# FFN seven-product path: an ACT-paced gap between two products of one PSUM bank, plus a column offset for the last output-weight chunk

A Trainium2 kernel in Tile, reviewed for correctness before it was run.

## The reference

~~~python
import jax, jax.numpy as jnp
from jax import lax
import numpy as np
D_MODEL = 1024
BATCH = 1
SEQ = 512
DEPTH = 2
N_EVEN = (DEPTH + 1) // 2
N_ODD = DEPTH // 2
D_FF = 2816
RMS_EPS = 1e-6
ROPE_THETA = 10000.0
GLA_HEADS = 4
GLA_DK = 64
GLA_DV = 128
GLA_GATE_RANK = 16
GLA_GATE_TAU = 16.0
GLA_CHUNK = 64
POOL_WINDOWS = (2, 4, 8, 16)
POOL_GROUPS = 4
POOL_GROUP_DIM = 128
POOL_DIM = POOL_GROUPS * POOL_GROUP_DIM
ATT_HEADS = 8
ATT_KV_HEADS = 2
ATT_HEAD_DIM = 128
IDX_HEADS = 4
IDX_DIM = 64
TOPK_MAX = 256
Q_BLOCK = 128
EVEN_SIZES = (GLA_HEADS * GLA_DK, GLA_HEADS * GLA_DK, GLA_HEADS * GLA_DV, GLA_HEADS * GLA_DV, GLA_GATE_RANK, POOL_DIM)
EVEN_IN = sum(EVEN_SIZES)
EVEN_SPLITS = tuple(int(s) for s in np.cumsum(EVEN_SIZES)[:-1])
EVEN_MIX = GLA_HEADS * GLA_DV + POOL_DIM
ODD_SIZES = (ATT_HEADS * ATT_HEAD_DIM, ATT_KV_HEADS * ATT_HEAD_DIM, ATT_KV_HEADS * ATT_HEAD_DIM, IDX_HEADS * IDX_DIM, IDX_DIM, IDX_HEADS)
ODD_IN = sum(ODD_SIZES)
ODD_SPLITS = tuple(int(s) for s in np.cumsum(ODD_SIZES)[:-1])
ODD_MIX = ATT_HEADS * ATT_HEAD_DIM
kernel_name = "hybrid_gla_pool_dsa_macaron"
def rms_norm(x, g):
    xf = x.astype(jnp.float32)
    y = xf * lax.rsqrt(jnp.mean(xf * xf, axis=-1, keepdims=True) + RMS_EPS)
    return (y * g.astype(jnp.float32)).astype(x.dtype)
def swiglu(x, wi, wo):
    gate, up = jnp.split(x @ wi, 2, axis=-1)
    return (jax.nn.silu(gate) * up) @ wo
def rope(x, positions):
    d = x.shape[-1]
    inv = ROPE_THETA ** (-jnp.arange(0, d, 2, dtype=jnp.float32) / d)
    ang = positions.astype(jnp.float32)[..., None] * inv
    cos = jnp.cos(ang)[:, :, None, :]
    sin = jnp.sin(ang)[:, :, None, :]
    xf = x.astype(jnp.float32)
    x1, x2 = jnp.split(xf, 2, axis=-1)
    out = jnp.concatenate([x1 * cos - x2 * sin, x2 * cos + x1 * sin], axis=-1)
    return out.astype(x.dtype)
def gla_chunked(q, k, v, log_a):
    B, S, H, DK = q.shape
    DV = v.shape[-1]
    C = GLA_CHUNK
    n = S // C
    def to_chunks(t):
        return t.astype(jnp.float32).reshape(B, n, C, H, t.shape[-1]).transpose(1, 0, 3, 2, 4)
    qc = to_chunks(q.astype(jnp.float32) * (DK ** -0.5))
    kc, vc, ac = to_chunks(k), to_chunks(v), to_chunks(log_a)
    causal = jnp.tril(jnp.ones((C, C), dtype=bool))[:, :, None]
    def step(state, inp):
        qb, kb, vb, ab = inp
        b = jnp.cumsum(ab, axis=2)
        inter = jnp.einsum('bhcd,bhde->bhce', qb * jnp.exp(b), state)
        rel = jnp.where(causal, b[:, :, :, None, :] - b[:, :, None, :, :], -jnp.inf)
        scores = jnp.einsum('bhid,bhjd,bhijd->bhij', qb, kb, jnp.exp(rel))
        intra = jnp.einsum('bhij,bhje->bhie', scores, vb)
        b_last = b[:, :, -1, :]
        k_dec = kb * jnp.exp(b_last[:, :, None, :] - b)
        state = jnp.exp(b_last)[..., None] * state + jnp.einsum('bhcd,bhce->bhde', k_dec, vb)
        return state, inter + intra
    s0 = jnp.zeros((B, H, DK, DV), jnp.float32)
    _, out = lax.scan(step, s0, (qc, kc, vc, ac))
    return out.transpose(1, 0, 3, 2, 4).reshape(B, S, H, DV)
def multiscale_pool(u):
    B, S, _ = u.shape
    ug = u.astype(jnp.float32).reshape(B, S, POOL_GROUPS, POOL_GROUP_DIM)
    csum = jnp.cumsum(ug, axis=1)
    t = jnp.arange(1, S + 1, dtype=jnp.float32)
    outs = []
    for g, w in enumerate(POOL_WINDOWS):
        c = csum[:, :, g]
        c_prev = jnp.pad(c, ((0, 0), (w, 0), (0, 0)))[:, :S]
        count = jnp.minimum(t, float(w))[None, :, None]
        outs.append((c - c_prev) / count - ug[:, :, g])
    return jnp.stack(outs, axis=2)
def gla_pool_mixer(hn, w_in, gate_w, gate_b, out_norm, pool_w, pool_scale, w_out):
    B, S, _ = hn.shape
    proj = hn @ w_in
    q, k, v, g, a_lr, u = jnp.split(proj, EVEN_SPLITS, axis=-1)
    log_a = jax.nn.log_sigmoid((a_lr @ gate_w + gate_b).astype(jnp.float32)) / GLA_GATE_TAU
    o = gla_chunked(q.reshape(B, S, GLA_HEADS, GLA_DK), k.reshape(B, S, GLA_HEADS, GLA_DK),
                    v.reshape(B, S, GLA_HEADS, GLA_DV), log_a.reshape(B, S, GLA_HEADS, GLA_DK))
    o = rms_norm(o, out_norm.reshape(GLA_HEADS, GLA_DV)).reshape(B, S, GLA_HEADS * GLA_DV)
    o = (o * jax.nn.silu(g.astype(jnp.float32))).astype(hn.dtype)
    p = multiscale_pool(u)
    p = jnp.einsum('bsgc,gcd->bsgd', p, pool_w.astype(jnp.float32)).reshape(B, S, POOL_DIM)
    p = (p * pool_scale.astype(jnp.float32)).astype(hn.dtype)
    return jnp.concatenate([o, p], axis=-1) @ w_out
def dsa_attention(q, k, v, qi, ki, wi):
    B, S, H, Dh = q.shape
    G = k.shape[2]
    R = H // G
    top_k = min(TOPK_MAX, S // 4)
    n_blocks = S // Q_BLOCK
    idx_scale = (IDX_DIM ** -0.5) * (IDX_HEADS ** -0.5)
    key_pos = jnp.arange(S)
    ki_f = ki.astype(jnp.float32)
    def block(i):
        start = i * Q_BLOCK
        qb = lax.dynamic_slice_in_dim(q, start, Q_BLOCK, axis=1).reshape(B, Q_BLOCK, G, R, Dh)
        qib = lax.dynamic_slice_in_dim(qi, start, Q_BLOCK, axis=1).astype(jnp.float32)
        wib = lax.dynamic_slice_in_dim(wi, start, Q_BLOCK, axis=1).astype(jnp.float32)
        q_pos = start + jnp.arange(Q_BLOCK)
        logits = jax.nn.relu(jnp.einsum('bthd,bsd->bths', qib, ki_f))
        iscore = jnp.einsum('bth,bths->bts', wib, logits) * idx_scale
        admissible = key_pos[None, :] <= q_pos[:, None]
        iscore = jnp.where(admissible[None], iscore, -jnp.inf)
        _, sel = lax.top_k(iscore, top_k)
        valid = sel <= q_pos[None, :, None]
        k_sel = jax.vmap(lambda a, ix: a[ix])(k, sel)
        v_sel = jax.vmap(lambda a, ix: a[ix])(v, sel)
        s = jnp.einsum('btgrd,btkgd->btgrk', qb.astype(jnp.float32), k_sel.astype(jnp.float32)) * (Dh ** -0.5)
        s = jnp.where(valid[:, :, None, None, :], s, -jnp.inf)
        p = jax.nn.softmax(s, axis=-1)
        o = jnp.einsum('btgrk,btkgd->btgrd', p, v_sel.astype(jnp.float32))
        return o.reshape(B, Q_BLOCK, H * Dh).astype(q.dtype)
    out = lax.map(block, jnp.arange(n_blocks))
    return out.transpose(1, 0, 2, 3).reshape(B, S, H * Dh)
def dsa_mixer(hn, positions, w_in, w_out):
    B, S, _ = hn.shape
    proj = hn @ w_in
    q, k, v, qi, ki, wi = jnp.split(proj, ODD_SPLITS, axis=-1)
    q = rope(q.reshape(B, S, ATT_HEADS, ATT_HEAD_DIM), positions)
    k = rope(k.reshape(B, S, ATT_KV_HEADS, ATT_HEAD_DIM), positions)
    v = v.reshape(B, S, ATT_KV_HEADS, ATT_HEAD_DIM)
    qi = rope(qi.reshape(B, S, IDX_HEADS, IDX_DIM), positions)
    ki = rope(ki.reshape(B, S, 1, IDX_DIM), positions)[:, :, 0]
    o = dsa_attention(q, k, v, qi, ki, wi)
    return o @ w_out
def setup_inputs(seed: int = 0) -> dict:
    key = jax.random.key(seed)
    ks = jax.random.split(key, 20)
    f32 = jnp.float32
    def nrm(k, shape, scale):
        return jax.random.normal(k, shape, f32) * scale
    def gain(k, shape):
        return 1.0 + 0.02 * jax.random.normal(k, shape, f32)
    x = jax.random.normal(ks[0], (BATCH, SEQ, D_MODEL), f32)
    positions = jnp.broadcast_to(jnp.arange(SEQ, dtype=jnp.int32)[None, :], (BATCH, SEQ)).astype(jnp.int32)
    return {
        "x": x,
        "positions": positions,
        "ffn1_norm": gain(ks[1], (DEPTH, D_MODEL)),
        "ffn1_wi": nrm(ks[2], (DEPTH, D_MODEL, 2 * D_FF), D_MODEL ** -0.5),
        "ffn1_wo": nrm(ks[3], (DEPTH, D_FF, D_MODEL), D_FF ** -0.5),
        "mix_norm": gain(ks[4], (DEPTH, D_MODEL)),
        "ffn2_norm": gain(ks[5], (DEPTH, D_MODEL)),
        "ffn2_wi": nrm(ks[6], (DEPTH, D_MODEL, 2 * D_FF), D_MODEL ** -0.5),
        "ffn2_wo": nrm(ks[7], (DEPTH, D_FF, D_MODEL), D_FF ** -0.5),
        "even_w_in": nrm(ks[8], (N_EVEN, D_MODEL, EVEN_IN), D_MODEL ** -0.5),
        "gla_gate_w": nrm(ks[9], (N_EVEN, GLA_GATE_RANK, GLA_HEADS * GLA_DK), GLA_GATE_RANK ** -0.5),
        "gla_gate_b": nrm(ks[10], (N_EVEN, GLA_HEADS * GLA_DK), 0.1),
        "gla_out_norm": gain(ks[11], (N_EVEN, GLA_HEADS * GLA_DV)),
        "pool_w": nrm(ks[12], (N_EVEN, POOL_GROUPS, POOL_GROUP_DIM, POOL_GROUP_DIM), POOL_GROUP_DIM ** -0.5),
        "pool_scale": gain(ks[13], (N_EVEN, POOL_DIM)),
        "even_w_out": nrm(ks[14], (N_EVEN, EVEN_MIX, D_MODEL), EVEN_MIX ** -0.5),
        "odd_w_in": nrm(ks[15], (N_ODD, D_MODEL, ODD_IN), D_MODEL ** -0.5),
        "odd_w_out": nrm(ks[16], (N_ODD, ODD_MIX, D_MODEL), ODD_MIX ** -0.5),
        "final_norm": gain(ks[17], (D_MODEL,)),
    }
def reference(x, positions, ffn1_norm, ffn1_wi, ffn1_wo, mix_norm, ffn2_norm, ffn2_wi, ffn2_wo,
              even_w_in, gla_gate_w, gla_gate_b, gla_out_norm, pool_w, pool_scale, even_w_out,
              odd_w_in, odd_w_out, final_norm):
    h = x
    for li in range(DEPTH):
        h = h + 0.5 * swiglu(rms_norm(h, ffn1_norm[li]), ffn1_wi[li], ffn1_wo[li])
        hn = rms_norm(h, mix_norm[li])
        if li % 2 == 0:
            j = li // 2
            mix = gla_pool_mixer(hn, even_w_in[j], gla_gate_w[j], gla_gate_b[j], gla_out_norm[j],
                                 pool_w[j], pool_scale[j], even_w_out[j])
        else:
            j = li // 2
            mix = dsa_mixer(hn, positions, odd_w_in[j], odd_w_out[j])
        h = h + mix
        h = h + 0.5 * swiglu(rms_norm(h, ffn2_norm[li]), ffn2_wi[li], ffn2_wo[li])
    return rms_norm(h, final_norm)
_drawn_inputs = setup_inputs
def setup_inputs(seed=0):
    import zlib
    import numpy as np
    out = dict(_drawn_inputs(seed))
    spreads = {}
    factors = {'ffn1_norm': 3.321,
     'ffn2_norm': 12.792,
     'gla_gate_b': 2.713,
     'gla_out_norm': 69.184,
     'pool_scale': 48.109,
     'final_norm': 23.562,
     'odd_w_in': 4.149,
     'odd_w_out': 4.071}
    for name, (base, spread) in spreads.items():
        noise = np.random.default_rng([zlib.crc32(name.encode()), seed]).standard_normal(out[name].shape)
        drawn = base * np.exp(spread * noise) if base else spread * noise
        out[name] = __import__('jax').numpy.asarray(drawn.astype(out[name].dtype))
    for name, factor in factors.items():
        out[name] = (out[name] * factor).astype(out[name].dtype)
    return out
~~~

## The kernel before

This version passed the check below.

Parts that the change does not touch are left out, as marked.

~~~python
import math
from contextlib import ExitStack
import numpy as np
import concourse.bass as bass
import concourse.tile as tile
from concourse import mybir
from concourse._compat import with_exitstack
F32 = mybir.dt.float32
F32R = mybir.dt.float32r
I32 = mybir.dt.int32
U8 = mybir.dt.uint8
AF = mybir.ActivationFunctionType
ALU = mybir.AluOpType
P = 128
S = 512
D = 1024
KD = D // P
DFF = 2816
NF = DFF // P
THIRDS = ((0, 8), (8, 15), (15, 22))
PLAIN = ((0, 1, 2, 3), (0, 1, 2), (0, 1, 2), (0, 1, 2))
UNIT = 1024
OUT_UNITS = (0, 1, 2, 3, 0, 1, 2, 3)
OUT_LAST = (0, 1, 2, 3, 2, 3, 0, 1)
UPAD = 64
RANK = 16
EPS = 1e-6
NEG_FILL = -3.0e38
NEG_TAKEN = -3.4e38
NEG_BIAS = -1.0e30
LEVELS = (64, 32, 16, 8, 4, 2)
WINDOWS = (2, 4, 8, 16)
MAGIC = 12582912.0
# ... lines 34 to 41 left out
TWO_PI = 2.0 * math.pi
BIG = TWO_PI * 4096.0
BIG_PARTS = _parts(BIG, (7, 7, 8, 24))
PI_PARTS = _parts(TWO_PI, (10, 10, 24))
C_GAIN = {"f1_0": 0, "mix_0": 8, "f2_0": 16, "f1_1": 24, "mix_1": 32, "f2_1": 40, "fin": 48}
C_GB = 56
C_ON = 58
C_PS = 62
C_INVA = 66
C_INVI = 67
C_SGNA = 68
C_SGNI = 69
C_CNT = 70
NCST = 86
class Schedule:
# ... lines 57 to 61 left out
    def add(self, eng, dur, fn, *deps):
        flat, todo = [], list(deps)
        while todo:
            d = todo.pop()
            if isinstance(d, (list, tuple)):
                todo.extend(d)
            elif d is not None:
                flat.append(d)
        t = Task(eng, dur, fn, flat, len(self.tasks))
        self.tasks.append(t)
        return t
    def run(self):
# ... lines 74 to 79 left out
        for t in reversed(tasks):
            t.late = min(t.late, at)
            for d in t.deps:
                d.late = min(d.late, t.late - d.dur - self.lag(d.eng, t.eng))
        queues = {}
        for t in tasks:
# ... lines 86 to 88 left out
        while any(queues.values()):
            best = None
            for eng, q in queues.items():
                for t in q[:1] if eng in ("PE", "SP") else q:
                    if all(d.end is not None for d in t.deps):
                        ready = max([clock[eng]] + [d.end + self.lag(d.eng, eng) for d in t.deps])
                        key = (ready, t.late, t.n)
# ... lines 96 to 113 left out
def trunk(ctx, tc, xT, pos, wi, wo, wev, walr, gw, pw, wevo, wod, wodx, wodo, cst, cident, cperm, cscan, clev, ccaus,
          out):
    nc = tc.nc
    V, A, G, T = nc.vector, nc.scalar, nc.gpsimd, nc.tensor
    ctx.enter_context(tc.manual_schedule())
    const = ctx.enter_context(tc.tile_pool(name="const", bufs=1))
    hgpool = ctx.enter_context(tc.tile_pool(name="hgpool", bufs=1))
    wpool = ctx.enter_context(tc.tile_pool(name="wpool", bufs=1))
    small = ctx.enter_context(tc.tile_pool(name="small", bufs=2))
    psum = ctx.enter_context(tc.tile_pool(name="psum", bufs=8, space=bass.MemoryType.PSUM))
    nps = [0]
    def bank(name="ps"):
        nps[0] += 1
        return psum.tile([P, S], F32, tag="ps", name=f"{name}{nps[0]}")
    chunks = []
    def chunk(kind, src, n, eng=V, units=(0, 1), off=0):
        chunks.append((kind, src, n, eng, units, off))
    def ffn_chunks(i):
        for t, (fa, fb) in enumerate(THIRDS):
            for f in range(fa, fb):
                if f in PLAIN[i]:
                    chunk("P", wi[i, f], 2048, units=(0, 1) if (len(PLAIN[i]) - f) % 2 == 0 else (2, 3), off=48)
                else:
                    chunk("S", wi[i, f], 2048, off=32)
            for m in range(0, KD, 3):
                n = (fb - fa) * P
                c0 = fa * KD * P + m * n
                chunk("O", wo[i, :, c0:c0 + min(3, KD - m) * n], min(3, KD - m) * n)
    def mix_chunks(them):
        for n, (src, eng, off) in enumerate(them):
            chunk("C", src, src.shape[-1], eng, ((2, 3), (0, 1))[n % 2], off)
    ffn_chunks(0)
    EVEN0 = len(chunks)
    chunk("A", walr, KD * RANK)
    mix_chunks([(wev[c], G if c > 1 else V, 0 if c in (2, 3) else 48) for c in range(8)]
               + [(wevo[c], V if c > 1 else G, 0) for c in range(4)])
    ffn_chunks(1)
    ffn_chunks(2)
    mix_chunks([(wod[0], V, 48), (wodx, V, 48)]
               + [(wod[c], V if c == 6 else G, 0 if c == 6 else 48) for c in range(1, 7)]
               + [(wodo[c], V if c > 1 else G, 0) for c in range(4)])
    ffn_chunks(3)
    parts = {}
    at = {"load": 0, "split": 0, "use": 0}
    srcs = [wpool.tile([P, 3584], F32, name=f"src{n}") for n in range(2)]
    wa_sb = wpool.tile([P, KD * 2 * RANK], F32R, name="wa_sb")
    wpool.tile([P, 16], F32, name="shift")
    def tail(n):
        c0 = 2048 + n // 2 * S
        return srcs[n % 2][:, c0:c0 + S]
    def unit_tile(u, off, name):
        n = (UNIT if u < 2 else UNIT + S) + UPAD
        return tuple(wpool.tile([P, n], F32R, tag=f"u{u}{x}", name=f"u{x}_{name}")[:, off:n] for x in "hl")
# ... lines 167 to 177 left out
    def split_small(c):
        both = wa_sb.rearrange("p (k s c) -> p k s c", s=2, c=RANK)
        x = srcs[c % 2][:, 0:KD * RANK].rearrange("p (k c) -> p k c", c=RANK)
        A.activation(both[:, :, 0], x, AF.Copy)
        V.tensor_tensor(both[:, :, 1], x, both[:, :, 0], op=ALU.subtract)
        parts[c] = wa_sb
    def split_hi(c, n):
        kind, src, cols, eng, units, off = chunks[c]
        hi, lo = unit_tile(units[n], off, f"{c}_{n}")
        parts.setdefault(c, []).append((hi, lo))
        w = min(UNIT, cols - n * UNIT)
        A.activation(hi[:, 0:w], srcs[c % 2][:, n * UNIT:n * UNIT + w], AF.Copy)
    def split_lo(c, n):
        kind, src, cols, eng, units, off = chunks[c]
        hi, lo = parts[c][n]
        w = min(UNIT, cols - n * UNIT)
        eng.tensor_tensor(lo[:, 0:w], srcs[c % 2][:, n * UNIT:n * UNIT + w], hi[:, 0:w], op=ALU.subtract)
    def w_split(pieces=None, before=None):
        c = at["split"]
        if c >= len(chunks):
            return
        at["split"] += 1
        kind, src, cols, eng, units, off = chunks[c]
        if kind == "A":
            split_small(c)
# ... lines 203 to 206 left out
        else:
            parts[c] = [unit_tile(u, off, f"{c}_{u}") for u in units]
            for n, (p0, p1) in enumerate(pieces):
                if before is not None:
                    before(n)
                hi, lo = (x[:, p0 % UNIT:p0 % UNIT + p1 - p0] for x in parts[c][p0 // UNIT])
                raw = srcs[c % 2][:, p0:p1]
                A.activation(hi, raw, AF.Copy)
                eng.tensor_tensor(lo, raw, hi, op=ALU.subtract)
        w_load()
# ... lines 217 to 223 left out
    def col(pair, a, b):
        if isinstance(pair, list):
            pair, a, b = pair[a // UNIT], a % UNIT, a % UNIT + b - a
        return pair[0][:, a:b], pair[1][:, a:b]
    h = []
    for m in range(KD):
        h.append(const.tile([P, S], F32, name=f"h{m}"))
    hg = [None] * KD
    acc = const.tile([P, S], F32, name="acc")
    R = const.tile([P, S], F32, name="R")
    rcol = const.tile([P, 4], F32, name="rcol")
    cs = const.tile([P, NCST], F32, name="cs")
    ident = const.tile([P, P], F32, name="ident")
    ones = const.tile([P, 2], F32, name="ones")
    dummy = const.tile([P, 1], F32, name="dummy")
    G.memset(ones[:, 0:1], 1.0 / D)
    G.memset(ones[:, 1:2], 1.0 / P)
    G.memset(dummy, 1.0)
    const2 = const.tile([P, 2], F32, name="const2")
    eps, halfpi = const2[:, 0:1], const2[:, 1:2]
    G.memset(eps, EPS)
    G.memset(halfpi, math.pi / 2)
    def table(func):
        A.activation(dummy, dummy, func)
    def rsqrt_cols(dst, ms, n, name):
        r_ = small.tile([P, n], F32, tag="rs_r", name=f"{name}_r")
        A.activation(r_, ms, AF.Abs_reciprocal_sqrt, bias=eps)
        m_ = small.tile([P, n], F32, tag="rs_m", name=f"{name}_m")
        V.tensor_scalar(m_, ms, EPS, -0.5, op0=ALU.add, op1=ALU.mult)
        t_ = small.tile([P, n], F32, tag="rs_t", name=f"{name}_t")
        V.tensor_tensor(t_, r_, r_, op=ALU.mult)
        V.tensor_tensor(t_, t_, m_, op=ALU.mult)
        V.scalar_tensor_tensor(dst, t_, 1.5, r_, op0=ALU.add, op1=ALU.mult)
    def rsqrt_wide(them):
        for _, ms, x, y in them:
            A.activation(x, ms, AF.Abs_reciprocal_sqrt, bias=eps)
            A.activation(y, x, AF.Square)
        for _, ms, x, y in them:
            A.activation(x, x, AF.Copy, scale=-0.5)
            V.scalar_tensor_tensor(y, ms, EPS, y, op0=ALU.add, op1=ALU.mult)
        for dst, _, x, y in them:
            V.scalar_tensor_tensor(dst, y, -3.0, x, op0=ALU.add, op1=ALU.mult)
    def wide_sum(ps, c, x, start=True, stop=True):
        T.matmul(ps, ones[:, c:c + 1].to_broadcast([P, P]), x, start=start, stop=stop)
    def spread(ps, cols):
        for j in range(4):
            T.matmul(ps[:, j * P:(j + 1) * P], cols[:, j:j + 1].to_broadcast([P, P]), ident,
                     start=True, stop=True)
    def post_hi(m, gain):
        gc = cs[:, C_GAIN[gain] + m:C_GAIN[gain] + m + 1]
        hi = hgpool.tile([P, S], F32R, tag=f"hgh{m}", name=f"hgh{m}_{gain}")
        lo = hgpool.tile([P, S], F32R, tag=f"hgl{m}", name=f"hgl{m}_{gain}")
        A.activation(hi, h[m], AF.Copy, scale=gc)
        hg[m] = (hi, lo)
    def post_lo(m, gain):
# ... lines 279 to 283 left out
    def squares(m, eng=None, a=0, b=S):
        if m == 0:
            A.activation(acc[:, a:b], h[m][:, a:b], AF.Square)
        else:
            sq = small.tile([P, S], F32, tag="sq", name=f"sq{m}")
            A.activation(sq[:, a:b], h[m][:, a:b], AF.Square)
            (eng or G).tensor_tensor(acc[:, a:b], acc[:, a:b], sq[:, a:b], op=ALU.add)
    def norm_a():
        st = bank("st")
        for j in range(4):
            T.matmul(st[:, j:j + 1], acc[:, j * P:(j + 1) * P], ones[:, 0:1], start=True, stop=True)
        rsqrt_cols(rcol, st[:, 0:4], 4, "n")
    def norm_b():
        rb = bank("rb")
        spread(rb, rcol)
        A.activation(R, rb, AF.Copy)
    def ffn(i, next_gain, rope_steps=None):
        last_ffn = next_gain is None
        with tc.tile_pool(name=f"ffn{i}", bufs=1) as fp, tc.tile_pool(name=f"ffnt{i}", bufs=2) as ft:
# ... lines 303 to 308 left out
            def new_bank(name):
# ... lines 310 to 312 left out
                return rec
            def ps_of(rec):
                if "ps" not in rec:
                    rec["ps"] = bank(rec["name"])
                return rec["ps"]
# ... lines 318 to 323 left out
            def load_up_to(c):
                while at["load"] <= min(c, len(chunks) - 1):
                    n = at["load"]
                    loaded[n] = add("SP", 1.0 + 2.3 * chunks[n][2] / 1024, lambda n=n: emit_load(n), src_free[n % 2])
                    src_free[n % 2] = []
                    at["load"] += 1
            def split_plain(c):
                kind, src, cols, eng, units, off = chunks[c]
                load_up_to(c)
                if kind == "A":
# ... lines 334 to 337 left out
                for n in range(-(-cols // UNIT)):
                    w = min(UNIT, cols - n * UNIT)
                    th = add("ACT", act_us(w), lambda n=n: split_hi(c, n), loaded.get(c), readers[units[n]])
                    tl = add("DVE", dve_us(w), lambda n=n: split_lo(c, n), th)
# ... lines 342 to 345 left out
            def split_part(c, u, held, a, n, *deps):
                raw = srcs[c % 2][:, a:a + n]
                def hi():
                    held[:] = [x[:, 0:n] for x in unit_tile(u, chunks[c][5], f"{c}_{a}")]
                    A.activation(held[0], raw, AF.Copy)
                th = add("ACT", act_us(n), hi, deps, readers[u])
                tl = add("DVE", dve_us(n), lambda: V.tensor_tensor(held[1], raw, held[0], op=ALU.subtract), th)
# ... lines 353 to 356 left out
            def norm(a=0, b=S, more=None):
                ms = bank("st")
                wide_sum(ms[:, a:b], 0, acc[:, a:b], stop=more is None)
                if more is not None:
                    wide_sum(ms[:, a:b], 0, more[:, a:b], start=False)
                x = ft.tile([P, S], F32, tag="sp", name="nx")
                y = ft.tile([P, S], F32, tag="sp", name="ny")
                rsqrt_wide([(R[:, a:b], ms[:, a:b], x[:, a:b], y[:, a:b])])
            def add_norm():
                rec = new_bank("st")
                t0 = add("PE", 0.9, lambda: wide_sum(ps_of(rec), 0, acc), rec["after"])
                def first():
                    state["x"] = ft.tile([P, S], F32, tag="sp", name="nx")
                    state["y"] = ft.tile([P, S], F32, tag="sp", name="ny")
                    A.activation(state["x"], ps_of(rec), AF.Abs_reciprocal_sqrt, bias=eps)
                    A.activation(state["y"], state["x"], AF.Square)
                    A.activation(state["x"], state["x"], AF.Copy, scale=-0.5)
                    table(AF.Silu)
                t1 = add("ACT", 3.2, first, t0)
                def second():
                    V.scalar_tensor_tensor(state["y"], ps_of(rec), EPS, state["y"], op0=ALU.add, op1=ALU.mult)
                    V.scalar_tensor_tensor(R, state["y"], -3.0, state["x"], op0=ALU.add, op1=ALU.mult)
                state["norm"] = add("DVE", 1.4, second, t1)
                rec["free"].append(state["norm"])
            TH = [fp.tile([P, 1024], F32R, tag=f"th{k}", name=f"th{k}") for k in range(4)]
            TL = [fp.tile([P, 1024], F32R, tag=f"tl{k}", name=f"tl{k}") for k in range(4)]
            fp.tile([P, 16], F32, name="shift")
            blocks = []
            gain = ("f1_0", "f2_0", "f1_1", "f2_1")[i]
            def add_blocks():
                prev = (None, None)
                for k in range(4):
# ... lines 389 to 391 left out
                    def b12(k=k, d=d, g1=g1, x1=x1):
                        d["b"] = ft.tile([P, 256], F32, tag="p5", name=f"b12_{k}")
                        A.activation(d["b"], x1[:, 256:512], AF.Copy, scale=g1)
                    def one(k=k, d=d, g1=g1, x1=x1):
                        d["s"] = ft.tile([P, S], F32, tag="up", name=f"tsa{k}")
# ... lines 397 to 401 left out
                    def two(k=k, d=d, g2=g2, x2=x2):
                        d["t"] = ft.tile([P, S], F32, tag="up", name=f"tsb{k}")
# ... lines 404 to 413 left out
                    t4 = add("DVE", v, four, t3)
                    h1 = add("ACT", a_, lambda k=k, d=d: A.activation(TH[k][:, 0:512], d["s"], AF.Copy), t2)
                    l1 = add("DVE", dve_us(512), lambda k=k, d=d: V.tensor_tensor(
                        TL[k][:, 0:512], d["s"], TH[k][:, 0:512], op=ALU.subtract), h1)
                    h2 = add("ACT", a_, lambda k=k, d=d: A.activation(TH[k][:, 512:1024], d["t"], AF.Copy, scale=-1.0),
                             t4)
                    l2 = add("DVE", dve_us(512), lambda k=k, d=d: V.scalar_tensor_tensor(
                        TL[k][:, 512:1024], d["t"], -1.0, TH[k][:, 512:1024], op0=ALU.mult, op1=ALU.subtract), h2)
                    prev = (l1, l2)
                    blocks.extend((l1, l2))
            g_ring, up_ring, sp_ring, p5_ring = [], [], [], []
            def after_ring(ring, n):
                return ring[-n] if len(ring) >= n else blocks + [state.get("norm")]
            acts, act_tiles = {}, {}
            def act_out(f, d, t_mult):
                j = f - THIRDS[d["third"]][0]
                def hi():
                    act_tiles[f] = (fp.tile([P, S], F32R, tag=f"acth{j}", name=f"acth{f}"),
                                    fp.tile([P, S], F32R, tag=f"actl{j}", name=f"actl{f}"))
                    A.activation(act_tiles[f][0], d["g"], AF.Copy)
                th = add("ACT", act_us(S), hi, t_mult, acts_free.get(j))
                tl = add("DVE", dve_us(S), lambda: V.tensor_tensor(act_tiles[f][1], d["g"], act_tiles[f][0],
# ... lines 436 to 440 left out
            def plain_products(f, t, c, w, tls, rest):
# ... lines 442 to 444 left out
                for q in range(4):
                    def mms(q=q):
                        w_ = w()
                        for k in (2 * q, 2 * q + 1):
                            for s, rec in enumerate((gp, up)):
                                mm3(ps_of(rec), col(w_, k * 256 + s * P, k * 256 + (s + 1) * P), hg[k],
                                    k == 0, k == KD - 1)
                    tp = add("PE", 12 * 0.2267, mms, tls[q // 2] if tls else None,
                             (gp["after"], up["after"]) if q == 0 else None)
                    readers[units[q // 2]].append(tp)
                    if rest and q < 3:
                        rest.pop(0)()
                    if i == 0 and f == 1 and q == 1:
                        add_norm()
                if f == 0:
# ... lines 460 to 462 left out
                def gate():
                    d["g"] = ft.tile([P, S], F32, tag="g", name=f"g{f}")
                    V.tensor_tensor(d["g"], ps_of(gp), R, op=ALU.mult)
                def evac():
                    t1 = add("DVE", dve_us(S) + 0.06, gate, tp, state["norm"], g_ring[-2:-1])
                    gp["free"].append(t1)
                    t2 = add("ACT", act_us(S), lambda: A.activation(d["g"], d["g"], AF.Silu), t1)
                    silus.append(t2)
                    t3 = add("DVE", dve_us(S) + 0.06, lambda: V.tensor_tensor(d["g"], ps_of(up), d["g"], op=ALU.mult), t2)
                    up["free"].append(t3)
                    act_out(f, d, t3)
                return evac
            def seven_products(f, t, c, parts_, tls, before):
                A_, BC = new_bank("a"), new_bank("bc")
                d = {"third": t}
                (ab, z, ds), (t_ab, t_z, t_ds) = parts_, tls
                def product(rec, half, st, j, mv, start, stop, *deps):
                    u, pair = st
                    def mms():
                        for k in range(4):
                            mm3(ps_of(rec)[:, half * 256:half * 256 + 256], col(tuple(pair), j * S + k * P, j * S + (k + 1) * P),
                                mv(k), start and k == 0, stop and k == 3, not start)
                    tp = add("PE", 12 * 0.1134, mms, deps)
                    readers[u].append(tp)
                    return tp
                def x_(tile_, half):
                    return lambda k: tuple(x[:, half * 256:half * 256 + 256] for x in hg[k + tile_])
                def t_(n):
                    return lambda k: (TH[k][:, n * 256:n * 256 + 256], TL[k][:, n * 256:n * 256 + 256])
                v, a_ = dve_us(256), act_us(256)
                def snap(name, dst, src):
                    def fn():
                        if name == "p1":
                            d["sp"] = ft.tile([P, S], F32, tag="sp", name=f"sp{f}")
                        if name == "p5":
                            d["p5"] = ft.tile([P, 256], F32, tag="p5", name=f"p5_{f}")
                        A.activation(dst(), src(), AF.Copy)
                    return fn
                p1 = product(A_, 0, ab, 0, x_(0, 0), True, True, t_ab, A_["after"])
                s1 = add("ACT", a_, snap("p1", lambda: d["sp"][:, 0:256], lambda: ps_of(A_)[:, 0:256]), p1,
                         after_ring(sp_ring, 2))
                if before:
                    before.pop(0)()
                p2 = product(BC, 0, ab, 1, x_(4, 0), True, True, t_ab, BC["after"])
                p5 = product(BC, 1, ds, 1, t_(0), True, True, t_ds, blocks, p2)
                s5 = add("ACT", a_, snap("p5", lambda: d["p5"], lambda: ps_of(BC)[:, 256:512]), p5,
                         after_ring(p5_ring, 2))
                if before:
                    before.pop(0)()
                p6 = product(A_, 0, z, 0, t_(2), False, True, t_z, s1)
                s2 = add("ACT", a_, snap("u2", lambda: d["sp"][:, 256:512], lambda: ps_of(A_)[:, 0:256]), p6)
                p3 = product(BC, 1, z, 1, x_(4, 1), False, True, s5)
                def gate():
                    d["g"] = ft.tile([P, S], F32, tag="g", name=f"g{f}")
                    V.tensor_tensor(d["g"], ps_of(BC), d["sp"], op=ALU.add)
                t1 = add("DVE", dve_us(S) + 0.06, gate, p3, s2, g_ring[-2:-1])
                sp_ring.append(t1)
                BC["free"].append(t1)
                t2 = add("DVE", dve_us(S), lambda: V.tensor_tensor(d["g"], d["g"], R, op=ALU.mult), t1)
                t3 = add("ACT", act_us(S), lambda: A.activation(d["g"], d["g"], AF.Silu), t2)
                silus.append(t3)
                def seven():
                    p7 = product(A_, 0, ds, 2, t_(1), False, True, s2)
                    def u3():
                        d["up"] = ft.tile([P, S], F32, tag="up", name=f"up{f}")
                        V.scalar_tensor_tensor(d["up"][:, 256:512], ps_of(A_)[:, 0:256], -1.0, d["p5"], op0=ALU.mult,
                                               op1=ALU.subtract)
                    d["u3"] = add("DVE", v + 0.03, u3, p7, s5, after_ring(up_ring, 2))
                    p5_ring.append(d["u3"])
                def four():
                    p4 = product(A_, 0, ds, 0, t_(3), False, True, d["u3"])
                    t4 = add("ACT", a_, lambda: A.activation(d["up"][:, 0:256], ps_of(A_)[:, 0:256], AF.Copy, scale=-1.0),
                             p4)
                    A_["free"].append(t4)
# ... lines 537 to 540 left out
            def seven_split(c, f):
                src = srcs[c % 2]
                load_up_to(c)
                def outer():
                    cc = src[:, 512:1024]
                    V.tensor_tensor(src[:, 1536:2560].rearrange("p (s c) -> p s c", s=2),
                                    src.rearrange("p (s c) -> p s c", c=S)[:, 2:6:3], cc[:, None, :].to_broadcast([P, 2, S]),
                                    op=ALU.add)
                ab, z, ds = [], [], []
                ga = 2 + (at["ds"] % 2)
                at["ds"] += 1
                t_ab = split_part(c, 0, ab, 2560, 1024, loaded.get(c))
                t0 = add("DVE", dve_us(1024), outer, loaded.get(c))
                t_ds = split_part(c, ga, ds, 1024, 1536, t0)
                t1 = add("DVE", dve_us(S), lambda: V.tensor_tensor(src[:, 0:512], src[:, 1536:2048], src[:, 2560:3072],
                                                                   op=ALU.add), t0)
# ... lines 557 to 559 left out
                load_up_to(c + 2)
                return ((0, ab), (1, z), (ga, ds)), (t_ab, t_z, t_ds)
            wo_parts, wo_tl = {}, {}
            def out_split(m, nb, c, t):
# ... lines 564 to 572 left out
            def out_task(rec, m, t, j0, j1):
                fa, fb = THIRDS[t]
                held = wo_parts[m]
                tp = add("PE", (j1 - j0) * 3 * 0.2267, lambda: out_mms(ps_of(rec), held, t, j0, j1), wo_tl[m],
                         rec["after"] if j0 == 0 else None, [acts[fa + j] for j in range(j0, j1)])
                readers[(OUT_LAST if t == 2 else OUT_UNITS)[m]].append(tp)
                return tp
            def scaled(m, ps, a=0, b=S):
                x = ft.tile([P, S], F32, tag="up", name=f"o{m}")
                V.scalar_tensor_tensor(x[:, a:b], ps[:, a:b], 0.5, R[:, a:b], op0=ALU.mult, op1=ALU.mult)
                V.tensor_tensor(h[m][:, a:b], h[m][:, a:b], x[:, a:b], op=ALU.add)
            def out_end(rec, m, t, tp):
                x = add("DVE", 2 * dve_us(S) + 0.06, lambda: scaled(m, ps_of(rec)), tp, up_ring[-2:-1])
                up_ring.append(x)
                rec["free"].append(x)
                if t < 2:
                    return
                if not last_ffn:
                    gc = cs[:, C_GAIN[next_gain] + m:C_GAIN[next_gain] + m + 1]
                    y = add("ACT", act_us(S), lambda: post_hi(m, next_gain), x)
# ... lines 593 to 603 left out
            def square_a(m):
                if m == 0:
                    A.activation(acc, h[m], AF.Square)
                else:
                    sq_tiles[m] = small.tile([P, S], F32, tag="sq", name=f"sq{m}")
# ... lines 609 to 612 left out
            def y_of(m):
                if m // 2 not in yt:
                    yt[m // 2] = fp.tile([P, 1024], F32, tag=f"th{m // 2}", name=f"y{m // 2}")
                return yt[m // 2][:, m % 2 * S:m % 2 * S + S]
            def final_copy(m, a=0, b=S):
                A.activation(y_of(m)[:, a:b], h[m][:, a:b], AF.Copy,
                             scale=cs[:, C_GAIN["fin"] + m:C_GAIN["fin"] + m + 1])
            at["ds"] = 0
            pending, late_evac = [], None
            for t, (fa, fb) in enumerate(THIRDS):
                for f in range(fa, fb):
                    c = at["use"]
                    at["use"] += 1
                    if chunks[c][0] == "P":
# ... lines 627 to 632 left out
                        while pending:
                            pending.pop(0)()
                        if late_evac is not None:
                            late_evac()
                            late_evac = None
# ... lines 638 to 644 left out
                nb = fb - fa
                whole = KD - 2 if last_ffn and t == 2 else KD
                if t == 2:
                    add("ACT", 1.3, lambda: table(AF.Abs_reciprocal_sqrt), silus)
                if rope_steps and t < 2:
                    dep = None
                    state["rope"] = rope_steps["ia"[t]]
                for m in range(KD):
# ... lines 653 to 662 left out
                    if m == 0:
# ... lines 664 to 670 left out
                        held_back = rec
                        if rope_steps and t < 2:
                            dep = tp
                            for fn in rope_steps["ia"[t]]:
# ... lines 675 to 683 left out
                for j in range(nb):
                    acts_free[j] = tp
            for c in range(at["use"], min(at["use"] + 2, len(chunks))):
                split_plain(c)
                at["split"] += 1
# ... lines 689 to 692 left out
            if last_ffn:
                pso = [bank("o"), bank("o")]
                sq7 = small.tile([P, S], F32, tag="sq", name="sq7")
                nb = THIRDS[2][1] - THIRDS[2][0]
                def piece(m, a, b, middle=None):
                    ps = pso[m - KD + 2]
                    out_mms(ps, wo_parts[m], 2, 0, 3, a, b)
                    if middle is not None:
                        middle()
                    out_mms(ps, wo_parts[m], 2, 3, nb, a, b)
# ... lines 703 to 732 left out
    def even_mixer():
        with tc.tile_pool(name="ev", bufs=1) as ev, tc.tile_pool(name="evt", bufs=2) as et:
            lev_m = ev.tile([P, len(LEVELS) * 64], U8, name="lev_m")
            lev_f = et.tile([P, len(LEVELS) * 64], F32, tag="dk", name="lev_f")
            nc.sync.dma_start(lev_f, clev)
            gw_sb = ev.tile([2 * RANK, 256], F32, name="gw_sb")
            nc.sync.dma_start(gw_sb[0:RANK], gw)
            nc.sync.dma_start(gw_sb[RANK:2 * RANK], gw)
            pw_sb = ev.tile([P, 4 * P], F32, name="pw_sb")
            nc.sync.dma_start(pw_sb, pw)
            heads2 = ev.tile([P, 2], F32, name="heads2")
            ev.tile([P, 40], F32, name="shift")
            scan_m = ev.tile([P, S], F32, tag="scan_m", name="scan_m")
            nc.sync.dma_start(scan_m, cscan)
            kb = []
            for i in range(3):
                t = ev.tile([P, 2 * S], F32, tag=f"kb{i}", name=f"kb{i}")
# ... lines 750 to 752 left out
            for i in range(2):
                t = ev.tile([P, 2 * S], F32, name=f"qb{i}")
# ... lines 755 to 760 left out
            alr = ev.tile([2 * RANK, S], F32, tag="alr", name="alr")
            k_sb = ev.tile([P, 2 * S], F32, name="k_sb")
            q_sb = ev.tile([P, 2 * S], F32, name="q_sb")
            v_sb = ev.tile([P, 4 * S], F32, name="v_sb")
            b = ev.tile([P, 2 * S], F32, name="b")
            az = ev.tile([P, 2 * S], F32, tag="ke", name="az")
            mn = ev.tile([P, 2 * S], F32, tag="qe", name="mn")
# ... lines 768 to 787 left out
            for t in range(2):
                z = bank("z")
                T.matmul(z, gw_sb[:, t * P:(t + 1) * P], alr, start=True, stop=True)
                pz.append(z)
            for t in range(2):
# ... lines 793 to 806 left out
            SD = ev.tile([P, 16 * P], F32, name="SD")
            lev, dkq = {}, {}
            def lev_a(li):
                B = LEVELS[li]
# ... lines 811 to 813 left out
                dk = et.tile([P, 2 * S], F32, tag="dk", name=f"dk{li}")
# ... lines 815 to 821 left out
            def lev_b(li):
                B = LEVELS[li]
# ... lines 824 to 840 left out
            def lev_merge(li):
                B = LEVELS[li]
# ... lines 843 to 850 left out
            qk = ev.tile([P, 2 * S], F32, tag="ke", name="qk")
# ... lines 852 to 895 left out
            def pool_a(gi, pu):
                up_ = et.tile([P, 16 + S], F32, tag="upad", name=f"upad{gi}")
# ... lines 898 to 900 left out
            def pool_b(gi, up_):
                w = WINDOWS[gi]
                cur, sh = up_, 1
                while sh < w:
                    nx = et.tile([P, 16 + S], F32, tag=f"pool{sh in (1, 4)}", name=f"pl{gi}_{sh}", bufs=1)
# ... lines 906 to 908 left out
                pp = ev.tile([P, S], F32, tag=f"pp{gi}", name=f"pp{gi}")
# ... lines 910 to 924 left out
            aa = ev.tile([P, 32], F32, name="aa")
# ... lines 926 to 931 left out
            ae = ev.tile([P, 32], F32, name="ae")
# ... lines 933 to 935 left out
            ke = ev.tile([P, 2 * S], F32, tag="ke", name="ke")
            qe = ev.tile([P, 2 * S], F32, tag="qe", name="qe")
# ... lines 938 to 970 left out
            for t in range(2):
                fk = ev.tile([P, 2 * S], F32, tag=f"kb{t}", name=f"far{t}")
# ... lines 973 to 1009 left out
            SA, SB = [], []
            for a_ in range(4):
                SA.append(hgpool.tile([P, S], F32, tag=f"hgl{a_}", name=f"SA{a_}"))
                SB.append(hgpool.tile([P, 256], F32, tag=f"hgh{a_ + 4}", name=f"SB{a_}"))
# ... lines 1014 to 1022 left out
            for gi in range(4):
# ... lines 1024 to 1026 left out
                hi = ev.tile([P, S], F32R, tag=("alr", "scan_m", "mixph2", "mixph3")[gi], name=f"mixph{gi}")
                lo = ev.tile([P, S], F32R, tag=f"pp{gi}", name=f"mixpl{gi}")
# ... lines 1029 to 1035 left out
            def head(hd):
# ... lines 1037 to 1049 left out
                sq = small.tile([P, S], F32, tag="sq", name=f"osq{hd}")
# ... lines 1051 to 1058 left out
            def head_norm(hds):
                them = []
                for hd in hds:
                    x = et.tile([P, 2 * S], F32, tag="dk", name=f"onx{hd}")
                    r = et.tile([P, 16 + S], F32, tag="upad", name=f"onr{hd}")[:, 0:S]
                    them.append((r, oms[hd], x[:, 0:S], x[:, S:2 * S]))
                rsqrt_wide(them)
                for hd, (r, *_) in zip(hds, them):
                    V.tensor_tensor(sgs[hd], sgs[hd], r, op=ALU.mult)
                    hl = ev.tile([P, 2 * S], F32R, tag=("kb0", "kb1", "kb2", "ke")[hd], name=f"mixo{hd}")
# ... lines 1069 to 1111 left out
    def rope_tables(rp, rt):
        pi_ = rt.tile([P, S], I32, tag="turn", name="pos_i")
        nc.sync.dma_start(pi_, bass.AP(tensor=pos.tensor, offset=pos.offset, ap=[[0, P], [1, S]]))
        pf = rt.tile([P, S], F32, name="pos_f")
        bg = {"i": [], "a": []}
        bg["i"].append(lambda: V.tensor_copy(pf, pi_))
        def one(nm, ci, cg):
            co = rp.tile([P, S], F32, tag=f"cos{nm}", name=f"cos{nm}")
            si = rp.tile([P, S], F32, tag=f"sin{nm}", name=f"sin{nm}")
            tabs[nm] = (co, si)
            mine = {}
            def begin():
                mine["r"] = rt.tile([P, S], F32, tag="ang", name=f"ang{nm}")
                mine["n"] = rt.tile([P, S], F32, tag="turn", name=f"turn{nm}")
                mine["s"] = rt.tile([P, S], F32, tag="hs", name=f"hs{nm}")
# ... lines 1127 to 1154 left out
    def odd_mixer():
        with tc.tile_pool(name="od", bufs=1) as od, tc.tile_pool(name="odt", bufs=2) as ot:
            caus = od.tile([P, P], F32, name="caus")
            nc.sync.dma_start(caus, ccaus)
            od.tile([P, 32], F32, name="shift0")
            qki = od.tile([P, 4 * S], F32, tag="x8", name="qki")
# ... lines 1161 to 1164 left out
            def tmp(tag, bufs, name):
                return ot.tile([P, S], F32, tag=tag, name=name, bufs=bufs)
# ... lines 1167 to 1211 left out
            def rope_a(dst, ps):
                xs = small.tile([P, S], F32, tag="sq", name="xs")
# ... lines 1214 to 1230 left out
            wiS = od.tile([P, 16], F32, name="wiS")
            od.tile([P, 48], F32, name="shift")
# ... lines 1233 to 1235 left out
            kr.append(rp.tile([P, S], F32, tag="cosi", name="kr0"))
            kr.append(rp.tile([P, S], F32, tag="sini", name="kr1"))
            rope_a(kr[0], pk0)
            isc = {}
            def index(j):
                n = (j + 1) * P
                sc = od.tile([P, n], F32, name=f"isc{j}")
# ... lines 1243 to 1256 left out
            def choose(js):
                m8s = {}
                for j in js:
                    m8s[j] = ot.tile([P, 8], F32, tag=f"m8{j}", name=f"m8_{j}_{len(rounds)}")
# ... lines 1261 to 1271 left out
            for g in range(2):
                t = od.tile([P, 4 * S], F32R, tag=("x8", "oTh1")[g], name=f"oTh{g}")
                ovh.append(t.rearrange("p (a c) -> p a c", c=S))
                t = od.tile([P, 4 * S], F32R, name=f"oTl{g}")
                ovl.append(t.rearrange("p (a c) -> p a c", c=S))
            probs = {}
            def scores(j, g):
# ... lines 1279 to 1286 left out
                for r, ps in enumerate(pss):
# ... lines 1288 to 1291 left out
                    mx = ot.tile([P, 1], F32, tag="mx", name=f"mx{j}_{hd}", bufs=4)
                    V.tensor_tensor_reduce(out=pr[:, 0:n], in0=ps, in1=bias[j], op0=ALU.add, op1=ALU.min,
                                           scale=-(P ** -0.5), scalar=3.0e38, accum_out=mx)
                    sm = ot.tile([P, 1], F32, tag="sm", name=f"sm{j}_{hd}", bufs=8)
# ... lines 1296 to 1305 left out
            ot.tile([P, 24], F32, tag="shift", name="shift")
            def turn(j, g):
                prs = probs.pop((j, g))
                ptbs[j, g] = []
                for s_ in range(j + 1):
# ... lines 1311 to 1313 left out
                    ph = ot.tile([P, S], F32R, tag="pth", name=f"pth{j}_{g}_{s_}", bufs=4)
                    pl = ot.tile([P, S], F32R, tag="ptl", name=f"ptl{j}_{g}_{s_}", bufs=4)
# ... lines 1316 to 1327 left out
            v_sb = (od.tile([P, 4 * 256], F32R, name="v_hi"), od.tile([P, 4 * 256], F32R, name="v_lo"))
# ... lines 1329 to 1357 left out
            def q_tile(t):
# ... lines 1359 to 1361 left out
                qr.append(tail(t) if t < 6 else od.tile([P, S], F32, name=f"qr{t}"))
# ... lines 1363 to 1414 left out
    rp = ctx.enter_context(tc.tile_pool(name="rope", bufs=1))
    with tc.tile_pool(name="ropet", bufs=1) as rt:
# ... lines 1417 to 1493 left out
_ORDER = ["xT", "pos", "wi", "wo", "wev", "walr", "gw", "pw", "wevo", "wod", "wodx", "wodo",
          "cst", "cident", "cperm", "cscan", "clev", "ccaus"]
def kernel(**inputs):
# ... lines 1497 to 1501 left out
    for name in _ORDER:
        a = np.ascontiguousarray(lay[name])
        arrays[f"in_{name}_dram"] = a
        args.append(nc.dram_tensor(f"in_{name}_dram", a.shape, mybir.dt.from_np(a.dtype), kind="ExternalInput").ap())
    o = nc.dram_tensor("out_0_dram", (P, KD, S), F32, kind="ExternalOutput").ap()
# ... lines 1507 to 1512 left out
~~~

## The change

When the seven-product FFN step has no carried-over work (`before` is empty), a short ScalarE copy of one PSUM column into a scratch column of `const2` is placed between products `p2` and `p5`, so the PE takes `p5` only after that copy. `const2` grows by one column to hold the result. The final output-weight chunk of the last FFN also starts 48 columns into its unit tile, as other chunks already do, which changes its SBUF placement and leaves the arithmetic alone.

~~~diff
--- before.py
+++ after.py
@@ -137,9 +137,10 @@
                     chunk("S", wi[i, f], 2048, off=32)
             for m in range(0, KD, 3):
                 n = (fb - fa) * P
                 c0 = fa * KD * P + m * n
-                chunk("O", wo[i, :, c0:c0 + min(3, KD - m) * n], min(3, KD - m) * n)
+                chunk("O", wo[i, :, c0:c0 + min(3, KD - m) * n], min(3, KD - m) * n,
+                      off=48 if i == 3 and t == 2 and m == 6 else 0)
     def mix_chunks(them):
         for n, (src, eng, off) in enumerate(them):
             chunk("C", src, src.shape[-1], eng, ((2, 3), (0, 1))[n % 2], off)
     ffn_chunks(0)
@@ -238,9 +239,9 @@
     dummy = const.tile([P, 1], F32, name="dummy")
     G.memset(ones[:, 0:1], 1.0 / D)
     G.memset(ones[:, 1:2], 1.0 / P)
     G.memset(dummy, 1.0)
-    const2 = const.tile([P, 2], F32, name="const2")
+    const2 = const.tile([P, 3], F32, name="const2")
     eps, halfpi = const2[:, 0:1], const2[:, 1:2]
     G.memset(eps, EPS)
     G.memset(halfpi, math.pi / 2)
     def table(func):
@@ -503,9 +504,12 @@
                          after_ring(sp_ring, 2))
                 if before:
                     before.pop(0)()
                 p2 = product(BC, 0, ab, 1, x_(4, 0), True, True, t_ab, BC["after"])
-                p5 = product(BC, 1, ds, 1, t_(0), True, True, t_ds, blocks, p2)
+                pause = None
+                if not before:
+                    pause = add("ACT", 0.25, lambda: A.activation(const2[:, 2:3], ps_of(BC)[:, 255:256], AF.Copy), p2)
+                p5 = product(BC, 1, ds, 1, t_(0), True, True, t_ds, blocks, p2, pause)
                 s5 = add("ACT", a_, snap("p5", lambda: d["p5"], lambda: ps_of(BC)[:, 256:512]), p5,
                          after_ring(p5_ring, 2))
                 if before:
                     before.pop(0)()
~~~

## The check

The check is the build for the chip, then a run in the instruction-level simulator with its race detector on. The run must end, and the outputs must be finite and agree with the reference within bounds. The ways it can end:

A. it passes
B. a data race: two accesses to the same memory (SBUF, PSUM or DRAM) that nothing orders, a PSUM bank conflict among them
C. a semaphore race: a wait that different increments can meet, or an increment or clear that is not ordered with a wait and can change what the wait sees
D. deadlock or hang: instructions wait on each other for ever, whether the build finds the cycle, the simulator stops, or the run times out
E. NaN or inf turns up in an output or on the way
F. wrong values: finite, but they differ from the reference by more than the check allows
G. a read of memory that was never written or still holds another tile's data, or an access out of bounds
H. the build refuses the kernel: no space, an operand or instruction that the hardware rules do not allow, or a check of the builder such as low-precision accumulation
I. the chip stops the program with an error

## The review, before the run

**The pause and PSUM bank BC (highest risk).** `p2 = product(BC, 0, ...)` writes columns 0:256 of the bank with start and stop both true. The new task reads `ps_of(BC)[:, 255:256]`. Column 255 is the last column `p2` writes, so the read is of written data in a closed group. `p2` is its dependency, so the copy is emitted after `p2`'s matmuls, and `ps_of(BC)` already holds the bank that `p2` created.

`p5` then writes columns 256:512 of the same bank with start true. No byte overlaps the ACT read, but the bank and all four quadrants do. The PSUM page of the Trainium skill says that a PE write beside a ScalarE read of one bank and quadrant is a collision even at disjoint columns. A semaphore must therefore order the two.

The Python dependency `..., blocks, p2, pause` fixes emission order: copy first, `p5` second. Tile tracks PSUM conflicts by bank within a tensor, so it makes the matmul wait for the copy. No PE work sits between them. The branch runs only when `before` is empty, so `before.pop(0)()` cannot insert another PE task. This is the place that deserves the least trust, because the ordering rests on bank-level rather than byte-level tracking.

**Accumulation bits.** `p5`'s start clears the bank's bits, including those of the finished `p2` half, exactly as before. `p3` accumulates only into half 1, whose bits `p5` set. The ACT read changes no bits.

**Bank reuse.** `BC["free"]` still holds only `t1`. The chain is pause → `p5` → `s5` → `p3` → `t1`, so freeing at `t1` covers the new reader.

**Deadlock.** The new edges `p2` → pause → `p5` follow creation order, so there is no cycle. PE is taken in order (`q[:1]`). The pause needs only `p2`, and ACT may take any ready task, so the pause cannot be stuck behind work that needs `p5`. `add` drops `None`, so `pause = None` is harmless, and `not before` also accepts `None`.

**Slots under a shifted schedule.** The delay, of which the copy itself is modelled as 0.25 µs, can reorder ACT and DVE emission. Visible rotating tiles are guarded by tasks rather than timing: `after_ring(sp_ring, 2)`, `after_ring(p5_ring, 2)`, `after_ring(up_ring, 2)`, `g_ring[-2:-1]`, `acts_free`, `readers[u]` and `src_free`. `u3` of one step precedes its `p4`, which precedes the next step's `p7` in PE order, so "up" tiles keep their order. Some guards lie in omitted lines, which leaves a small residue.

**const2.** Width 3 makes `const2[:, 2:3]` legal. Columns 0 and 1 (`eps`, `halfpi`) are untouched. Column 2 is written only by ACT and never read, so no uninitialised read follows. Repeated writes are same-engine and tracked, like `table` writing `dummy`. A [P,1] fp32 PSUM-to-SBUF `AF.Copy` is an ordinary ACT operation.

**Chunk offset.** The condition picks FFN 3, third 2, chunk m=6, which holds m=6 and 7. `THIRDS[2]` has 7 blocks, so each output needs 7·128 = 896 columns. `OUT_LAST[6]` and `OUT_LAST[7]` are units 0 and 1, each 1024+64 = 1088 wide. After the offset 1040 remain, and 896 fit. The start moves by 192 bytes, aligned for fp32r, and offset 48 is already used by plain and mixer chunks.

`split_part` takes the offset from `chunks[c][5]` and stores slices in `held`, so consumers index relative to the offset start. The 48 skipped columns are never read. The DMA source range and the raw position in `srcs` do not depend on `off`.

**Numerics.** No product, operand or PE accumulation order changes. The copied value feeds nothing, so the top-k selection downstream sees the same numbers.

**Names and scope.** `const2`, `A` and `BC` are visible in `seven_products`; `i`, `t` and `m` are live in `ffn_chunks`.

Chances: A 93%, B 2%, C 0.5%, D 2%, E 0.3%, F 0.7%, G 0.7%, H 0.6%, I 0.2%.

Forecast: A

## The result

The version passed the check. It also gave the right result on a Trainium2 chip.

## An earlier try

An earlier version of this change produced NaN or inf:

~~~text
NonfiniteError: dt.float32@dummy_90_set:[[1, 128], [1, 1]]_acted has 3 nonfinite elements, 2.34375%
~~~

From that version to this one:

~~~diff
--- before.py
+++ after.py
@@ -234,19 +234,19 @@
     R = const.tile([P, S], F32, name="R")
     rcol = const.tile([P, 4], F32, name="rcol")
     cs = const.tile([P, NCST], F32, name="cs")
     ident = const.tile([P, P], F32, name="ident")
     ones = const.tile([P, 2], F32, name="ones")
     dummy = const.tile([P, 1], F32, name="dummy")
     G.memset(ones[:, 0:1], 1.0 / D)
     G.memset(ones[:, 1:2], 1.0 / P)
     G.memset(dummy, 1.0)
-    const2 = const.tile([P, 2], F32, name="const2")
+    const2 = const.tile([P, 3], F32, name="const2")
     eps, halfpi = const2[:, 0:1], const2[:, 1:2]
     G.memset(eps, EPS)
     G.memset(halfpi, math.pi / 2)
     def table(func):
         A.activation(dummy, dummy, func)
     def rsqrt_cols(dst, ms, n, name):
         r_ = small.tile([P, n], F32, tag="rs_r", name=f"{name}_r")
         A.activation(r_, ms, AF.Abs_reciprocal_sqrt, bias=eps)
         m_ = small.tile([P, n], F32, tag="rs_m", name=f"{name}_m")
@@ -501,19 +501,19 @@
                     return fn
                 p1 = product(A_, 0, ab, 0, x_(0, 0), True, True, t_ab, A_["after"])
                 s1 = add("ACT", a_, snap("p1", lambda: d["sp"][:, 0:256], lambda: ps_of(A_)[:, 0:256]), p1,
                          after_ring(sp_ring, 2))
                 if before:
                     before.pop(0)()
                 p2 = product(BC, 0, ab, 1, x_(4, 0), True, True, t_ab, BC["after"])
                 pause = None
                 if not before:
-                    pause = add("ACT", 0.25, lambda: A.activation(dummy, ps_of(BC)[:, 255:256], AF.Copy), p2)
+                    pause = add("ACT", 0.25, lambda: A.activation(const2[:, 2:3], ps_of(BC)[:, 255:256], AF.Copy), p2)
                 p5 = product(BC, 1, ds, 1, t_(0), True, True, t_ds, blocks, p2, pause)
                 s5 = add("ACT", a_, snap("p5", lambda: d["p5"], lambda: ps_of(BC)[:, 256:512]), p5,
                          after_ring(p5_ring, 2))
                 if before:
                     before.pop(0)()
                 p6 = product(A_, 0, z, 0, t_(2), False, True, t_z, s1)
                 s2 = add("ACT", a_, snap("u2", lambda: d["sp"][:, 256:512], lambda: ps_of(A_)[:, 0:256]), p6)
                 p3 = product(BC, 1, z, 1, x_(4, 1), False, True, s5)
                 def gate():
~~~

## Which parts matter

Each of these was run through the same check:

- the change without its part at lines 141 to 141 (from `chunk("O", wo[i, :, c0:c0 + min(3, KD - m) * n], min(3, KD - m) * n)`) of the kernel before: passed the check
- the change without its part at lines 242 to 242 (from `const2 = const.tile([P, 2], F32, name="const2")`) of the kernel before: was refused by the build ("IndexError: slice (Some(2), Some(3), None) for dimension 1 is out of range [0, 2] for [128, 2] /   line 1417, in trunk: ffn(0, "mix_0") /   line 694, in ffn: sch.run()")
- the change without its part at lines 507 to 507 (from `p5 = product(BC, 1, ds, 1, t_(0), True, True, t_ds, blocks, p2)`) of the kernel before: passed the check

## Why

**Destination of the new copy.** This place decides the result, and the earlier try shows it. That version wrote the PSUM column to `dummy` and stopped with `NonfiniteError: dt.float32@dummy_90_set:[[1, 128], [1, 1]]_acted has 3 nonfinite elements, 2.34375%`. The only differences from there to this version are the wider `const2` and the destination `const2[:, 2:3]`.

`dummy` looks like a dead scratch column, but `table` runs `A.activation(dummy, dummy, func)`. Each table switch therefore reads the current content and writes the function of it back. The chain starts from `G.memset(dummy, 1.0)`. A copy from PSUM replaces the value derived from that 1.0 with data-dependent sums, one per partition. Later functions such as `AF.Silu` and `AF.Abs_reciprocal_sqrt` then act on those.

Three of 128 partitions left the finite range. Which function did it is not shown, and further table calls may lie in omitted lines. In this version column 2 of `const2` is written by the copy alone. `eps` and `halfpi` are columns 0 and 1, so no printed code reads column 2.

**Width.** With two columns the build refused the kernel: `IndexError: slice (Some(2), Some(3), None) for dimension 1 is out of range [0, 2] for [128, 2]`. The widening is needed by the slice.

**The read of bank BC.** `p2` writes columns 0:256 and is a dependency of the copy, so column 255 holds a finished value. `p5` lists `pause`. `Schedule.run` considers a task only when `all(d.end is not None for d in t.deps)`, so the copy is emitted before `p5`'s matmuls. Tile then orders the two instructions, because it tracks PSUM by bank although the columns are disjoint. The race detector raised nothing.

Reading column 256 instead would have touched the half that `p5` is the first to fill in this step, before `p5` ran (not run).

**Release of BC.** In the printed lines `BC["free"]` records only `t1`. The chain pause, `p5`, `s5`, `p3`, `t1` places the copy before the release. Had `pause` been left out of `p5`'s dependencies, nothing in the printed code would tie the copy to that release. The scheduler could then emit it after the bank had been handed on (not run).

**Accumulation.** `p5` with start true clears the bank's written-bits, as it did before the change. The ACT read does not alter them, and `p3` adds only to the half that `p5` has just written.

**Offset of the last output chunk.** Third 2 has 7 blocks, so each output takes 896 columns. `OUT_LAST` gives units 0 and 1 for m = 6 and 7. A tile of 1088 columns less 48 leaves 1040, which is enough. Without this part the kernel also passed, so the offset is not needed to pass the check.

**What the evidence does not settle.** Without the part at the `p5` line, which holds the pause, the kernel passed too, so the pause is not needed for correctness in the simulator. No timing is shown for the pause or the offset. Omitted lines, `out_split` among them, are covered by the passing run and not by reading.

## On a chip

The chip run gave the right result, which is some favourable evidence that the ScalarE read and the following PE write stay apart in one bank and quadrant. The copied value feeds no output, so a disturbed copy alone would not have shown in the result. The page "PSUM — Partial Sum Buffer" of the Trainium skill says such an overlap raises an error or returns wrong data on silicon, disjoint columns included. Whether the pause or the offset changes speed on the chip rests on nothing shown.

## The review in hindsight

The forecast was right. The deciding step was under `const2`: "Column 2 is written only by ACT and never read", together with "The copied value feeds nothing". That is exactly what separates this version from the earlier try.

The bank argument was also sound: it named the same-bank, disjoint-column pair, showed that the dependency fixes emission order, and followed the chain to `t1` to cover the release.

One comparison was loose. "Repeated writes are same-engine and tracked, like `table` writing `dummy`" treats the two scratch columns as alike. `table` also reads `dummy`, in `A.activation(dummy, dummy, func)`, so its content is live between calls. The comparison holds for ordering but passes over the property that made `dummy` an unsafe destination.

## What to carry to other kernels

When a new instruction needs a throwaway destination, search for every read of the buffer chosen. A tile named `dummy` that is updated in place by an activation carries state, and data-dependent values put there can turn nonfinite without feeding any output. Give the write a column of its own and widen the tile that holds it. When a new reader of a PSUM bank is added, follow the dependencies from it to the task that releases the bank, and check that the next PE write to that bank is ordered after it even at other columns.
